# A change to a kernel

A Trainium2 kernel in Tile. Each change is traced through the code before it is run; then its result is given, and at the end why.

## The inputs

From the reference program:

~~~python
D_MODEL = 1024
BATCH = 1
SEQ = 512
DEPTH = 1
CHUNK = 64
Q_BLOCK = 128
SB_HEADS = 8
SB_HEAD_DIM = 64
SB_WIDTH = SB_HEADS * SB_HEAD_DIM
HG_HEADS = 4
HG_HEAD_DIM = 128
HG_WIDTH = HG_HEADS * HG_HEAD_DIM
N_BRANCH = 2
D_FF = 4 * D_MODEL
IN_COLS = 3 * SB_WIDTH + 4 * HG_WIDTH + N_BRANCH * D_MODEL
EPS = 1e-6
DEPTH_2 = 2
GRID_W = 64
CTX_LEN = 256
N_MIXERS = 2
N_A = (DEPTH_2 + 1) // 2
N_B = DEPTH_2 // 2
MLA_HEADS = 8
QK_NOPE = 128
QK_ROPE = 64
V_DIM = 128
QK_DIM = QK_NOPE + QK_ROPE
Q_LORA = 384
KV_LORA = 256
ROPE_THETA = 10000.0
GM_CHUNK = 128
GM_GROUPS = 8
GM_HALF = 2 * D_MODEL
GM_GROUP_DIM = GM_HALF // GM_GROUPS
FFN_HIDDEN = 4 * D_MODEL
N_MOD = 6
_drawn_inputs = setup_inputs
def setup_inputs(seed=0):
    out = dict(first_inputs(seed))
    for name, value in second_inputs(seed + 1).items():
        if name != "x":
            out[name + "_2"] = value
    return out
def setup_inputs(seed=0):
    import zlib
    import numpy as np
    out = dict(_drawn_inputs(seed))
    spreads = {}
    factors = {'b_gate': 6.064,
     'lb_logits': 2.766,
     'hg_norm_g': 3.349,
     'ctx_2': 4.913,
     'norm_mix_g_2': 3.259,
     'mla_q_a_norm_2': 8.0,
     'mla_kv_a_norm_2': 8.0,
     'mla_q_norm_2': 8.0,
     'mla_k_norm_2': 8.0,
     'gm_ln_g_2': 5.454,
     'gm_ln_b_2': 24.207,
     'gm_bs_2': 5.698,
     'norm_ffn_g_2': 4.561}
    for name, (base, spread) in spreads.items():
        noise = np.random.default_rng([zlib.crc32(name.encode()), seed]).standard_normal(out[name].shape)
        drawn = base * np.exp(spread * noise) if base else spread * noise
        out[name] = __import__('jax').numpy.asarray(drawn.astype(out[name].dtype))
    for name, factor in factors.items():
        out[name] = (out[name] * factor).astype(out[name].dtype)
    return out
~~~

## The kernel

This version passes the check below. Parts that the changes do not touch are left out, as marked.

~~~python
from contextlib import ExitStack, contextmanager
import numpy as np
import concourse.bass as bass
import concourse.tile as tile
from concourse import mybir
F32 = mybir.dt.float32
F32R = mybir.dt.float32r
BF16 = mybir.dt.bfloat16
U8 = mybir.dt.uint8
U32 = mybir.dt.uint32
I32 = mybir.dt.int32
AF = mybir.ActivationFunctionType
ALU = mybir.AluOpType
AX = mybir.AxisListType
PSUM = bass.MemoryType.PSUM
T = 512
TC = 256
EPS = 1e-6
ORDER = """
H0f0 S0f1 S0f2 S0f0 S0a S0z0 S0t0 S0z1 S0z2 S0t1 S0t2 S0z3 S0z4 S0t3 S0v0 H0f1 H0f2 S0t4 H0f3 S1f2 H0a H0c S1f1
S0z5 S0z6 H0b H0d H0e H0l7 H0l4 H0l1 S1f0 H0l5 H0l2 S0t5 S0t6 H0l0 H0l6 H0l3 S0z7 H0o H0p H0r S0t7 S0v1 S1a S1z0
S1t0 S1z1 S1t1 S1z2 S1t2 S1z3 S1t3 S1z4 S1z5 S1v0 S1t4 S1t5 H2f2 S1z6 S1z7 S2f0 S1t6 S2f1 S1t7 S2f2 S1v1 S2a
S2z0 S2t0 S3f1 S2z1 H1f1 S2z2 S2z3 S2t1 S2t2 S2t3 H1f0 S2z4 S2z5 S2v0 S2t4 S2t5 S2z6 S3f0 S2z7 H3f3 S2t6 H1f2
S2t7 H1f3 H1a H1c S2v1 H1b H1d H1e H1l7 S3f2 S3a H1l3 H2f3 S3z0 H1l2 S3t0 S3z1 H1l4 H1l6 S3z2 H3f0 H1l0 S3t1
S3t2 S3z3 S3t3 S3z4 S3v0 H1l5 S3z5 S3t4 H1l1 S3t5 S3z6 S3t6 H2f1 H1o H1p B4 S3z7 S3t7 H2f0 H2a H1r H2c H2b H2d
H2e H2l7 H2l4 S3v1 H3f2 A0 B5 H2l6 G0 H2l1 A1 H3f1 G1 H2l5 H3a H2l0 H2l3 H2l2 H3c H3b H3d H3e H3l3 H3l2 H3l7 A2
H3l1 H3l0 G2 H3l4 A3 H3l6 G3 H3l5 H3o A6 H2o A4 H2p G4 H3p H2r A5 G5 G6 B0 H3r M0 B7 A7 G7 B1 B3 M1 B2 M2 M3 M4
B6 M5 M6 M7
"""
TAGS = dict(sb=6, hg=16, gate=7)
LATER = (15, 32, 14, 26, 7, 26, 8, 29, 8, 40, 10, 31, 14, 40, 5, 29)
ADA = ((2, 2, 3, 4, 5, 6, 8, 8, 9, 9, 10, 11, 12, 13, 14, 15, 18, 19, 20, 21, 22, 23, 25, 26, 27, 28, 29, 30, 31, 32, 33, 34, 36, 37, 38, 39, 40, 41, 42, 43, 44, 45, 46, 47, 48, 50, 51, 51), (4, 5, 6, 7, 8, 9, 10, 11, 12, 13, 14, 15, 16, 17, 18, 19, 20, 21, 22, 23, 24, 25, 26, 27, 28, 29, 30, 31, 32, 33, 34, 35, 36, 37, 38, 39, 40, 41, 42, 43, 44, 45, 46, 47, 48, 49, 50, 51))
WARM = 9
FAST = (False, True)
MIXED = ("m0 m1 m2 p0 m3 p1 m4 p2 m5 p3 m6 m7", "m0 m1 p0 m2 p1 m3 m4 p2 m5 p3 m6 m7")
HALF = (slice(0, TC), slice(TC, T))
LEVELS = (64, 32, 16, 8, 4, 2, 1)
COLS = (
    ("g1", 8), ("bg", 16), ("lba", 4), ("lbb", 4), ("hgg", 4), ("g2", 8), ("gf", 8),
    ("ab0", 48), ("ab1", 48), ("nm0", 8), ("nm1", 8), ("nf0", 8), ("nf1", 8),
    ("qan", 3), ("kvan", 2), ("qnn", 1), ("qnp", 1), ("knn", 1), ("knp", 1), ("lng", 16), ("lnb", 16),
)
COL = {}
_at = 0
for _n, _w in COLS:
    COL[_n] = _at
    _at += _w
NCOL = _at
def cut(rs, c):
    return [(h[:, c], l[:, c]) for h, l in rs]
BANKS = dict(k="P", K="PO", q="P", Q="P", v="PO", t="O", a="O", w="P")
BEGIN = "a0 a1 z0 k0 k1 a2 k2 z2 q0 q1 z1 q2 n0 q3 v0 n1 Q2 Q0 K0 v1 K2 v2"
UNITS = ("s0 t0 s1 m0 v0* t1 v1* m1 v2* v3* p0 t2 v4* v5* K1* Q1* p1 o0 o1 o2 p2 o3",
# ... lines 54 to 56 left out
MAN = ""
TAIL = "t0 t1 t2 p0 p1 p2 w3"
ENG = dict(scale="P", kr="DP", kp="DP", pt="D", v="D", k="D", cos="P")
CTX = (20, 22, 25, 26, 27, 28, 30)
class Kernel:
    def __init__(self, ctx, tc, aps, tap=None):
        self.ctx, self.tc, self.nc, self.a = ctx, tc, tc.nc, aps
        self.tap = tap or (lambda *x: None)
    def S(self, n=T, dt=F32, name="t"):
        return self.sp.tile([128, n], dt, tag="s", name=name)
    def H(self, name="t"):
        return self.hp.tile([128, TC], F32, tag="h", name=name)
    def F(self, n=T, dt=F32, name="f", tag="f"):
        return self.fp.tile([128, n], dt, tag=tag, name=name, bufs=self.tags.get(tag))
    def P(self, name="ps"):
        return self.pp.tile([128, 512], F32, tag="ps", name=name)
    def O(self, name="po"):
        return self.pp.tile([128, 512], F32, tag="po", name=name)
    def Q(self, name="pq", tag="pq"):
        return self.pq.tile([128, 512], F32, tag=tag, name=name, bufs=self.banks[tag])
    @contextmanager
    def phase(self, name, banks, **tags):
        tc = self.tc
        with tc.tile_pool(name=f"f{name}", bufs=1, reuse_waits="tile") as self.fp, ExitStack() as es:
            self.tags, self.banks = tags, banks
            self.pq = es.enter_context(tc.tile_pool(name=f"q{name}", bufs=1, space=PSUM, reuse_waits="tile"))
            yield
    def col(self, name, i=0):
        c = COL[name] + i
        return self.cols[:, c:c + 1]
    def tt(self, out, a, b, op, eng=None):
        (eng or self.nc.vector).tensor_tensor(out=out, in0=a, in1=b, op=op)
    def stt(self, out, a, s, b, op0, op1, eng=None):
        (eng or self.nc.vector).scalar_tensor_tensor(out=out, in0=a, scalar=s, in1=b, op0=op0, op1=op1)
    def act(self, out, x, func, scale=1.0, bias=0.0, **k):
        self.nc.scalar.activation(out=out, in_=x, func=func, scale=scale, bias=bias, **k)
    def split_into(self, hi, lo, x, gain=None, eng=None):
        nc = self.nc
        if gain is None:
            nc.scalar.copy(hi, x)
            self.tt(lo, x, hi.bitcast(F32), ALU.subtract, eng)
        else:
            self.act(hi, x, AF.Copy, scale=gain)
            self.stt(lo, x, gain, hi.bitcast(F32), ALU.mult, ALU.subtract)
    def split(self, x, gain=None, n=T, tag=None, eng=None):
        if tag is None:
            hi, lo = self.S(n, F32R, "hi"), self.S(n, F32R, "lo")
        else:
            hi, lo = self.F(n, F32R, "hi", tag), self.F(n, F32R, "lo", tag)
        self.split_into(hi, lo, x, gain, eng)
        return hi, lo
    def wraw(self, src):
        n = src.shape[-1]
        raw = self.wp.tile([128, 1024], F32, tag="wr", name="wr")[:, :n]
        self.last_load = self.nc.sync.dma_start(raw, src)
        return raw
    def wload(self, src):
        n = src.shape[-1]
        raw = self.wraw(src)
        hi = self.wp.tile([128, 1024], F32R, tag="wh", name="wh")[:, :n]
        lo = self.wp.tile([128, 1024], F32R, tag="wl", name="wl")[:, :n]
        self.split_into(hi, lo, raw)
        return hi, lo
    def wkeep(self, src):
        raw, out = self.wraw(src), []
        for i in range(2):
            w = self.split(raw[:, 512 * i:512 * i + 512], tag="f")
            out += self.wsplit(w, 4)
        return out
    def wsplit(self, w, k, c=128):
        hi, lo = w
        return [(hi[:, i * c:(i + 1) * c], lo[:, i * c:(i + 1) * c]) for i in range(k)]
    def mm3(self, out, ls, rs, start=True, stop=True, **k):
        n = len(ls)
        for i, ((lh, ll), (rh, rl)) in enumerate(zip(ls, rs)):
            for j, (l, r) in enumerate(((lh, rh), (lh, rl), (ll, rh))):
                self.nc.tensor.matmul(out, l, r, start=start and i == j == 0, stop=stop and i == n - 1 and j == 2, **k)
                self.tick(out.shape[-1])
    def region(self):
        self.due, self.open = [], self.tc.manual_schedule(engines={mybir.EngineType.PE})
        self.open.__enter__()
    def region_end(self):
        while self.due:
            self.due.pop(0)[1]()
        self.open.__exit__(None, None, None)
        self.due = self.open = None
    def later(self, n, f):
        self.due.append([n, f])
    def tick(self, n):
        if self.due:
            for d in self.due:
                d[0] -= n / 256
            for d in [d for d in self.due if d[0] <= 0]:
                self.due.remove(d)
                d[1]()
    def soon(self):
        return self.tc.high_priority(offset=400)
    def mm(self, out, l, r, start=True, stop=True):
        self.nc.tensor.matmul(out, l, r, start=start, stop=stop)
    def recip(self, out, x):
        self.nc.vector.reciprocal(out=out, in_=x)
    class Sum:
        def __init__(self, k, n=T, gains=None):
            self.k, self.n, self.gains, self.acc = k, n, gains, []
# ... lines 161 to 174 left out
        def half(self, x, z, m):
            k, g = self.k, self.gains
            sq = k.H("sq")
            k.act(sq, x[:, HALF[z]], AF.Square)
            a = [y[:, HALF[z]] for y in self.acc]
            k.tt(a[0], a[0], sq, ALU.add)
            if g is not None:
                k.stt(a[1], sq, g[:, m, 1:2], a[1], ALU.mult, ALU.add)
        def collect(self, out, z):
            k, n = self.k, len(self.acc)
            for i, x in enumerate(self.acc):
                for t in range(2):
                    c = slice(TC * z + 128 * t, TC * z + 128 * t + 128)
                    r = k.ones[:, 0:2] if n == 1 else k.sel[:, 2 * i:2 * i + 2]
                    k.mm(out[:, 2 * t:2 * t + 2], x[:, c], r, i == t == 0, i == n - 1 and t == 1)
    def small(self, n=8, dt=F32, name="c"):
        return self.cp.tile([128, 16], dt, tag="c", name=name)[:, :n]
    def sums(self, acc, n=T, bank=None):
        ps = (bank or self.P)()
        for t in range(n // 128):
            self.mm(ps[:, 2 * t:2 * t + 2], acc[:, 128 * t:128 * t + 128], self.ones[:, 0:2])
        return ps[:, :n // 64]
    def rsqrt(self, out, x, d):
        v = self.nc.vector
        a = self.small(16, name="ra")[:, :x.shape[1]]
        v.tensor_scalar(out=a, in0=x, scalar1=1.0 / d, scalar2=EPS, op0=ALU.mult, op1=ALU.add)
        self.newton(out, a)
    def newton(self, out, a):
        b = self.small(16, name="rb")[:, :a.shape[1]]
        self.nc.vector.tensor_scalar(out=out.bitcast(I32), in0=a.bitcast(I32), scalar1=-0.5, scalar2=1597463007.0,
                                     op0=ALU.mult, op1=ALU.add)
        for _ in range(3):
            self.tt(b, out, out, ALU.mult)
            self.stt(b, b, -0.5, a, ALU.mult, ALU.mult)
            self.stt(out, b, 1.5, out, ALU.add, ALU.mult)
    def spread(self, c, n=T, bank=None, i=0):
        k = n // 128
        d = self.S(n, name="diag")
        self.tt(d.rearrange("p (k c) -> p k c", c=128), self.ident[:, None, :].to_broadcast([128, k, 128]),
                c.rearrange("p (k two) -> p k two", two=2)[:, :, i:i + 1].to_broadcast([128, k, 128]), ALU.mult)
        ps = (bank or self.P)()
        self.mm(ps[:, :n], self.ones, d)
        return ps[:, :n]
    def rstd(self, acc, d, n=T, bank=None):
        c = self.small()[:, :n // 64]
        self.rsqrt(c, self.sums(acc, n, bank), d)
        return self.spread(c, n, bank)
    def mod_gain(self, norm, m, which):
        o = self.kp.tile([128, 8], F32, tag=f"mg{self.uid}", name="mg")
        self.uid += 1
        sc = m[:, 8 * which:8 * which + 8]
        c = COL[norm]
        self.stt(o, sc, 1.0, self.cols[:, c:c + 8], ALU.add, ALU.mult)
        return o
    def first(self, ps, ws, xs):
        for c in HALF:
            todo = [(i, x, p, w) for i, x in enumerate(cut(xs, c)) for p, w in zip(ps, ws)]
            for i, x, p, w in sorted(todo, key=lambda t: ps.index(t[2])) if c is HALF[1] else todo:
                self.mm3(p[:, c], w[i:i + 1], [x], i == 0, i == len(xs) - 1)
        self.region_end()
    def down(self, srcs, rs, bank, residual, sums, done, whole=4, begun={}):
        for m in range(whole):
            ps = begun[m][0] if m in begun else bank()
            for i, src in enumerate(srcs[m] if m not in begun else ()):
                self.mm3(ps, self.wsplit(self.wload(src), 8), rs[8 * i:8 * i + 8], i == 0, i == len(srcs[m]) - 1)
            x = residual(m, ps, slice(0, T))
            sums.add(x, m)
        todo = [(m, i) for m in range(whole, 8) for i in range(len(srcs[m]))]
        when, self.edge = LATER[4 * self.edge:4 * self.edge + 4], self.edge + 1
        kept = {}
        self.region()
        for z, c in enumerate(HALF):
            cols = self.O()
            for m in range(whole, 8)[::1 - 2 * z]:
                ps = bank()[:, :TC]
                order = list(enumerate(srcs[m]))[::1 - 2 * z]
                for i, src in order:
                    if z == 0:
                        kept[m, i] = self.wkeep(src) if (m, i) != todo[-1] else self.wsplit(self.wload(src), 8)
                    self.mm3(ps, kept[m, i], cut(rs[8 * i:8 * i + 8], c), i == order[0][0], i == order[-1][0])
                last = m == (7 if z == 0 else whole)
                with self.soon():
                    x = residual(m, ps, c)
                    sums.half(x, z, m)
                if not last:
                    continue
                def norm(z=z, cols=cols, when=when):
                    with self.soon():
                        sums.collect(cols, z)
                        then = done(z, cols)
                        def spread():
                            with self.soon():
                                r = self.spread(then[0], TC, self.P, then[2])
                            then[1](r)
                        self.later(when[2 * z + 1], spread)
                self.later(when[2 * z], norm)
    def renorm(self, norm, m, which):
        state = []
        def done(z, cols):
            if not state:
                self.xs = [(self.S(T, F32R, "hl"), self.S(T, F32R, "hl")) for _ in range(8)]
                state.append(self.mod_gain(norm, m, which + 1))
            c = self.small()[:, :4]
            self.rsqrt(c, cols[:, :4], 1024)
            return (c, lambda r: self.modulate(self.xs, self.x, r, state[0], m[:, 8 * which:8 * which + 8], HALF[z]), 0)
        return done
    def modulate(self, out, xs, r, gains, shifts, c):
        for k in range(8):
            t = self.H("mod")
            self.stt(t, xs[k][:, c], gains[:, k:k + 1], r, ALU.mult, ALU.mult)
            hi, lo = (x[:, c] for x in out[k])
            if k % 2:
                self.act(t, t, AF.Identity, bias=shifts[:, k:k + 1])
                self.nc.scalar.copy(hi, t)
                self.tt(lo, t, hi.bitcast(F32), ALU.subtract, self.nc.gpsimd)
            else:
                self.act(hi, t, AF.Identity, bias=shifts[:, k:k + 1])
                self.stt(lo, t, shifts[:, k:k + 1], hi.bitcast(F32), ALU.add, ALU.subtract)
    def context(self):
        nc, a, mc = self.nc, self.a, self.m[2]
        cx, sc = [], self.Sum(self, TC)
        for k in range(8):
            x = self.F(TC, name="cx", tag="cx")
            nc.sync.dma_start(x, a["ctxT"][k])
            sc.add(x)
            cx.append(x)
        yield
        r = self.rstd(sc.acc[0], 1024, TC)
        xc = [(self.F(TC, F32R, "hl", "xc"), self.F(TC, F32R, "hl", "xc")) for _ in range(8)]
        self.modulate(xc, cx, r, self.mod_gain("nm0", mc, 1), mc[:, 0:8], slice(0, TC))
        yield
        hi, lo, pe = self.S(T, F32R, "ckv"), self.S(T, F32R, "ckv"), self.S(name="pe")
        raw, ss = [], self.Sum(self, TC)
        for i in range(2):
            ps = self.P()[:, :TC]
            self.mm3(ps, self.wsplit(self.wload(a["wkv_a"][i]), 8), xc)
            ss.add(ps)
            t = self.H("ckv")
            self.act(t, ps, AF.Copy, scale=self.col("kvan", i))
            raw.append(t)
            yield
        ps = self.P()[:, :TC]
        self.mm3(ps, self.wsplit(self.wload(a["wkv_a"][2]), 8), xc)
        self.act(pe[:, TC:], ps, AF.Square)
        self.act(pe[:, :TC], ps, AF.Copy, scale=self.col("knp"))
        yield
        r = self.rstd(ss.acc[0], 256, TC)
        c = []
        for i in range(2):
            self.tt(raw[i], raw[i], r, ALU.mult)
            self.split_into(hi[:, HALF[i]], lo[:, HALF[i]], raw[i])
            c.append((hi[:, HALF[i]], lo[:, HALF[i]]))
        self.ctx_kv = c, pe[:, :TC], pe[:, TC:]
    def ada_begin(self):
        nc, a = self.nc, self.a
        self.sc = []
        for i in range(2):
            t = self.F(1024, F32, "silu", "silu")
            nc.sync.dma_start(t, a["cc"][i:i + 1, :].to_broadcast([128, 1024]))
            for j in range(2):
                v = t[:, j * 512:(j + 1) * 512]
                s = self.S(name="sg")
                self.act(s, v, AF.Sigmoid)
                self.tt(v, v, s, ALU.mult)
            self.sc.append(t)
    def ada(self, layer, lo, hi):
        nc = self.nc
        for n in range(lo, hi):
            w = self.wp.tile([128, 1024], F32, tag="wr", name="ada")
            nc.sync.dma_start(w, self.a["ada"][layer, n])
            outs = [(self.m[layer], self.sc[0])]
            if layer == 0 and n < 16:
                outs.append((self.m[2], self.sc[1]))
            for m, s in outs:
                d = self.F(1024, BF16, "adaj", "adaj")
                nc.vector.scalar_tensor_tensor(out=d, in0=w, scalar=1.0, in1=s, op0=ALU.mult, op1=ALU.mult,
                                               accum_out=m[:, n:n + 1])
        c = COL[f"ab{layer}"]
        for m in ([self.m[0]] if layer == 0 else [self.m[1]]):
            self.tt(m[:, lo:hi], m[:, lo:hi], self.cols[:, c + lo:c + hi], ALU.add)
        if layer == 0 and lo < 16:
            h = min(hi, 16)
            self.tt(self.m[2][:, lo:h], self.m[2][:, lo:h], self.cols[:, c + lo:c + h], ALU.add)
    def block_sums(self, xs, eng=None):
        B = [[] for _ in range(7)]
        a0, a1 = HALF
        add, sub = ALU.add, ALU.subtract
        def step(k):
            x, y = (self.S(name="bx") for _ in range(2))
            for z, (h, l) in ((x, xs[k]), (y, xs[k + 4])):
                self.tt(z, h.bitcast(F32), l.bitcast(F32), add, eng)
            out = [(self.F(TC, F32R, "bh", "cb"), self.F(TC, F32R, "bl", "cb")) for _ in range(3)]
            out.append(tuple(z[:, a1] for z in xs[k]))
            t, u = (self.S(name="bt") for _ in range(2))
# ... lines 369 to 378 left out
    def seven(self, w, w_next, B, eng):
# ... lines 380 to 386 left out
        def pair(*parts):
            h, l = (self.wp.tile([128, 1024], F32R, tag=t, name=t) for t in ("wh", "wl"))
            for i, p in enumerate(parts):
                c = slice(512 * i, 512 * i + 512)
                self.split_into(h[:, c], l[:, c], p)
            return [self.wsplit((h[:, 512 * i:512 * i + 512], l[:, 512 * i:512 * i + 512]), 4) for i in range(len(parts))]
        self.tt(s3, a11, a21, sub, eng)
        self.tt(s1, a21, a22, add, eng)
# ... lines 395 to 402 left out
        u = [self.S(name="u") for _ in range(2)]
        k = dict(skip_group_check=True)
        self.mm3(x[:, a0], w11, B[0], True, True)
        nc.scalar.copy(p, x[:, a0])
        self.mm3(y[:, a1], w3, B[6], True, False)
        self.mm3(y[:, a0], w1, B[4], False, True)
        nc.scalar.copy(s, y)
        self.mm3(x[:, a1], w2, B[5], False, True, **k)
# ... lines 411 to 419 left out
        return u
    def mlp(self, w1, w2, xs, residual, scale=None, extra=None, down=None, halves=True, fast=None):
        step = [0]
        def tick():
            if extra:
                extra(step[0])
                step[0] += 1
# ... lines 427 to 450 left out
        def ff2(g, acts, tiles=range(8)):
            if g == 3 and down:
                self.down([[w2[g * 8 + m]] for m in range(8)], acts, self.Q, residual, *down)
                return
            for m in tiles:
                w = self.wload(w2[g * 8 + m])
                ps = self.Q()
                self.mm3(ps, self.wsplit(w, 8), acts)
                x = residual(m, ps, slice(0, T))
                if g == 3:
                    self.nc.sync.dma_start(self.a["out"][m], x)
                tick()
        def ff1_fast(g, j, r):
            u = self.seven(w1[g * 8 + j], w1[g * 8 + j + 4], B, fast)
            for i in (1, 0):
                self.stt(u[i], u[i], 0.0, u[i], ALU.max, ALU.mult)
                r[j + 4 * i] = self.split(u[i], tag="f")
                tick()
        if fast:
            B, sums = self.block_sums(xs)
            late = []
            acts = ff1(0, lambda j: late.append(sums(j - 3)) if 3 <= j < 7 else None)
            for f in late:
                f()
            for g in range(3):
                nx = [None] * 8
                for what in (MIXED[0] if g == 0 else MIXED[1]).split():
                    i = int(what[1])
                    if what[0] == "p":
# ... lines 480 to 490 left out
    def run(self):
        nc, tc, ctx, a = self.nc, self.tc, self.ctx, self.a
        self.uid, self.edge, self.due = 0, 0, None
        self.kp = kp = ctx.enter_context(tc.tile_pool(name="const", bufs=1))
        self.wp = ctx.enter_context(tc.tile_pool(name="w", bufs=3))
        self.sp = ctx.enter_context(tc.tile_pool(name="s", bufs=30))
        self.cp = ctx.enter_context(tc.tile_pool(name="c", bufs=12))
        self.dp = ctx.enter_context(tc.tile_pool(name="d", bufs=1, space=bass.MemoryType.DRAM))
        self.pp = ctx.enter_context(tc.tile_pool(name="ps", bufs=2, space=PSUM))
        self.cols = kp.tile([128, NCOL], F32, tag="cols", name="cols")
        self.ones = kp.tile([128, 128], F32, tag="ones", name="ones")
        nc.vector.memset(self.ones, 1.0)
        self.eps = kp.tile([128, 1], F32, tag="eps", name="eps")
        nc.vector.memset(self.eps, EPS)
        self.ident = kp.tile([128, 128], F32, tag="ident", name="ident")
        self.sel = kp.tile([128, 8], F32, tag="sel", name="sel")
        self.m = m0, m1, mc = [kp.tile([128, 48], F32, tag=f"m{i}", name="m") for i in range(3)]
        with self.phase("a", dict(wT=3, o=1), xs=16, qv=8, hm=2, rs=1, lb=1, **TAGS):
            self.mixer_one()
        self.hp = ctx.enter_context(tc.tile_pool(name="h", bufs=6))
        with self.phase("b", dict(pq=4), f=32, relu=2, silu=2, adaj=1, cx=8, xc=16):
            self.mlp_one()
        with self.phase("c", dict(pl=2, pc=1, o=1), cs=2, pe0=1, kd=1, ckv0=4, v=13, qpe=4, qn=5, k=16, pt=4,
                        pr=4, sm=6, rq=2):
            self.mla(m0, mc)
        with self.phase("d", dict(pq=4), f=34, relu=3, silu=2, adaj=1):
            self.mla_out(m0)
            self.tap("x2", self.x)
            self.modulated_mlp(0, m0)
        self.tap("x3", self.x)
        with self.phase("e", dict(pq=4), f=44, big=3, st=4, mv=4, rv=4, b=2):
            self.gmlp(m1)
        self.tap("x4", self.x)
        with self.phase("f", dict(pq=4), f=32, relu=4, cb=24):
            self.modulated_mlp(1, m1)
    def mlp_one(self):
        nc, a, h = self.nc, self.a, self.x
        xs = [self.split(h[m], self.col("g2", m)) for m in range(8)]
        self.tap("h", h)
        ssq, r2 = self.ss, []
        def scale():
            if not r2:
                r = self.S(name="rstd")
                nc.scalar.copy(r, self.rstd(ssq.acc[0], 1024))
                r2.append(r)
            return r2[0]
        self.ada_begin()
        g2 = self.kp.tile([128, 16], F32, tag="g2", name="g2").rearrange("p (k two) -> p k two", two=2)
        nc.vector.memset(g2[:, :, 0:1], 1.0)
        gf = self.cols[:, COL["gf"]:COL["gf"] + 8].unsqueeze(2)
        self.tt(g2[:, :, 1:2], gf, gf, ALU.mult)
        m0 = self.m[0]
        def residual(m, ps, c):
            self.tt(h[m][:, c], h[m][:, c], ps, ALU.add)
            return h[m]
        ctx = self.context()
        def extra(i):
            for n in range(48):
                if ADA[0][n] == i:
                    self.ada(0, n, n + 1)
            if i in CTX:
                next(ctx, None)
        self.c1 = self.kp.tile([128, 8], F32, tag="c1", name="c1")
        gs = self.kp.tile([128, 8], F32, tag="gh", name="gh")
        def done(z, cols):
            if z == 0:
                self.xs = [(self.S(T, F32R, "hl"), self.S(T, F32R, "hl")) for _ in range(8)]
                self.tt(gs, self.mod_gain("nm0", m0, 1), self.cols[:, COL["gf"]:COL["gf"] + 8], ALU.mult)
            a, e, v = self.small(4), self.small(4), self.nc.vector
            v.tensor_scalar(out=a, in0=cols[:, :4], scalar1=1.0 / 1024, scalar2=None, op0=ALU.mult)
            a1, a2 = (a.rearrange("p (t two) -> p t two", two=2)[:, :, i:i + 1] for i in range(2))
            v.tensor_scalar(out=a1, in0=a1, scalar1=EPS, scalar2=None, op0=ALU.add)
            self.stt(a2, a1, EPS, a2, ALU.mult, ALU.add)
            self.newton(e, a)
            v.tensor_copy(out=self.c1[:, 4 * z:4 * z + 4], in_=e)
            return e, lambda r: self.modulate(self.xs, h, r, gs, m0[:, 0:8], HALF[z]), 1
        self.h = h
        self.mlp(a["ff1"], a["ff2"], xs, residual, scale, extra,
                 (self.Sum(self, gains=g2), done), False)
        self.tap("h2", h)
    def mixer_one(self):
# ... lines 572 to 574 left out
        for m in (0, 4, 8):
            parts[m] = [self.wp.tile([128, 1024], d, tag=t, name=t) for t, d in (("wr", F32), ("wh", F32R), ("wl", F32R))]
            ws[m] = parts[m][1:]
        x = [self.S(name="x") for _ in range(8)]
        with tc.manual_schedule(engines={mybir.EngineType.SP}):
            nc.sync.dma_start(self.cols, a["cols"])
            for k in range(8):
                c = slice(128 * k, 128 * k + 256)
                nc.sync.dma_start(x[k], a["xT"][k])
                for m, (raw, _, _) in parts.items() if k % 2 == 0 else ():
                    nc.sync.dma_start(raw[:, c], a["w_in"][m][:, c])
            nc.sync.dma_start(self.ident, a["ident"])
        ps = self.O()
        for _ in range(WARM):
# ... lines 589 to 601 left out
        def norm():
            if not state:
                state["r"] = self.S(name="rstd")
                nc.scalar.copy(state["r"], self.rstd(ssq.acc[0], 1024, bank=self.O))
            return state["r"]
        def feat(m, name="u", tag="f"):
            ps = pre.pop(m, None)
            if ps is None:
                w = self.wload(a["w_in"][m])
                ps = self.P()
                self.mm3(ps, self.wsplit(w, 8), xs)
            t = self.F(name=name, tag=tag)
            self.tt(t, ps, norm(), ALU.mult)
            return t
# ... lines 616 to 628 left out
        def gate(b, m):
            t = gates[b, m] = feat(28 + 8 * b + m, "gate", "gate")
            self.act(t, t, AF.Sigmoid, bias=self.col("bg", 8 * b + m))
# ... lines 632 to 697 left out
        def turn(h, i):
            if i == 0:
                bank = [self.Q("wT", "wT") for _ in range(3)]
                s["wT"] = [bank[0], bank[1], bank[2], bank[1][:, 384:]]
            b = s["b", h, i]
            for j in range(i + 1):
                nc.tensor.transpose(s["wT"][j][:, 128 * (i - j):128 * (i - j) + 128], b[:, 128 * j:128 * j + 128],
                                    self.ident)
# ... lines 706 to 721 left out
        def qkv(i):
            s[i] = feat(4 * i + p, "qkv", "sb")
# ... lines 724 to 747 left out
        ca, cb = (self.cols[:, COL[n]:COL[n] + 4] for n in ("lba", "lbb"))
# ... lines 749 to 758 left out
    def hgrn(self, h, do, feat, out):
        nc, lb, oml, masks, reset, s = self.nc, self.lb, self.oml, self.masks, self.reset, {}
        C3 = lambda x: x.rearrange("p (c t) -> p c t", t=128)
        def fiqg(i):
            s[i] = feat(12 + 4 * i + h, "fiqg", "hg")
# ... lines 764 to 795 left out
        def edges():
            q, k, b = s[2], s["k"], s["b"]
            eb = self.F(name="eb", tag="hg")
            self.act(eb, b, AF.Exp)
            qe = self.F(name="qe", tag="hg")
            self.tt(qe, q, eb, ALU.mult)
            d = self.F(name="d", tag="hg")
            b3 = C3(b)
            self.tt(C3(d), b3[:, :, 127:128].to_broadcast([128, 4, 128]), b3, ALU.subtract)
            self.act(d, d, AF.Exp)
            self.tt(d, d, k, ALU.mult)
            s.update(eb=eb, qe=qe, d=d)
        def turn():
            d = s["d"]
            kt = self.O("kt")
            for j in range(3):
                nc.tensor.transpose(kt[:, 128 * j:128 * j + 128], d[:, 128 * j:128 * j + 128], self.ident)
            kd = self.F(name="kd", tag="hg")
            nc.scalar.copy(kd[:, :384], kt[:, :384])
            s["kd"] = kd
        def states():
            kd, v, eb = s["kd"], s["v"], s["eb"]
            sp = self.O("sp")
            for j in range(3):
                self.mm(sp[:, 128 * j:128 * j + 128], kd[:, 128 * j:128 * j + 128], v[j])
            st = self.F(name="st", tag="hg")
            nc.scalar.copy(st[:, 0:128], sp[:, 0:128])
            for j in range(1, 3):
                self.stt(st[:, 128 * j:128 * j + 128], st[:, 128 * j - 128:128 * j], eb[:, 128 * j + 127:128 * j + 128],
                         sp[:, 128 * j:128 * j + 128], ALU.mult, ALU.add)
            sT = self.F(name="sT", tag="hg")
            nc.gpsimd.memset(sT, 0.0)
            s.update(st=st, sT=sT)
        def level(l):
            q, k, b, sT = s[2], s["k"], s["b"], s["sT"]
            ps = self.O("sc")
            if l < 7:
                w = LEVELS[l]
                x = self.F(name="x", tag="hg")
                B = lambda y: y.rearrange("p (c t) -> p c t", t=2 * w)
                ref = B(b)[:, :, w - 1:w].to_broadcast([128, T // (2 * w), w])
                self.tt(B(x)[:, :, 0:w], ref, B(b)[:, :, 0:w], ALU.subtract, nc.gpsimd)
                self.tt(B(x)[:, :, w:], B(b)[:, :, w:], ref, ALU.subtract, nc.gpsimd)
                self.act(x, x, AF.Exp)
                self.tt(B(x)[:, :, 0:w], B(x)[:, :, 0:w], B(k)[:, :, 0:w], ALU.mult)
                self.tt(B(x)[:, :, w:], B(x)[:, :, w:], B(q)[:, :, w:], ALU.mult)
                ls = rs = x
            else:
                ls, rs = k, q
            for j in range(4):
                c = slice(128 * j, 128 * j + 128)
                self.mm(ps[:, c], ls[:, c], rs[:, c])
            nc.vector.copy_predicated(C3(sT), masks[l], C3(ps))
        def output():
            v, sT, st, qe = (s[i] for i in ("v", "sT", "st", "qe"))
            o = self.O("o")
            for j in range(4):
                c = slice(128 * j, 128 * j + 128)
                self.mm(o[:, c], v[j], sT[:, c], stop=j == 0)
                if j:
                    self.mm(o[:, c], st[:, 128 * j - 128:128 * j], qe[:, c], start=False)
            self.tap(f"ohr{h}", [o])
            ss = self.Sum(self)
# ... lines 859 to 862 left out
        def norm():
            c = s["c"] = self.small()
            self.rsqrt(c, self.sums(s["ss"], T, self.O), 128)
        def gated():
            oo = s["oo"]
            self.tt(oo, oo, self.spread(s["c"], T, self.O), ALU.mult)
            self.tt(oo, oo, s[3], ALU.mult)
            self.tap(f"ohg{h}", [oo])
            out[h] = oo
        n = f"H{h}"
        for i in range(4):
            do[f"{n}f{i}"] = lambda i=i: fiqg(i)
        for x, f in zip("acbdeopr", (gates, decay, edges, turn, states, output, norm, gated)):
            do[n + x] = f
        for l in range(8):
            do[f"{n}l{l}"] = lambda l=l: level(l)
    def residual(self, m, ps, gate, c):
        self.stt(self.x[m][:, c], ps, gate, self.x[m][:, c], ALU.mult, ALU.add)
        return self.x[m]
    def modulated_mlp(self, layer, m):
        nc, a = self.nc, self.a
        xs = self.xs
        if layer == 0:
            self.ada_begin()
        def residual(i, ps, c):
            return self.residual(i, ps, m[:, 40 + i:41 + i], c)
        def extra(i):
            for n in range(48):
                if layer == 0 and ADA[1][n] == i:
                    self.ada(1, n, n + 1)
        self.mlp(a["f1"][layer], a["f2"][layer], xs, residual, None, extra,
                 (self.Sum(self), self.renorm("nm1", self.m[1], 0)) if layer == 0 else None, fast=FAST[layer] and nc.vector)
    def mla(self, m, mc):
        nc, a = self.nc, self.a
        xs = self.xs
        self.saved = self.dp.tile([8, 128, T], F32, tag="saved", name="saved")
        cos, sin = self.F(name="cos", tag="cs"), self.F(name="sin", tag="cs")
        nc.sync.dma_start(cos, a["cos"])
        nc.sync.dma_start(sin, a["sin"])
        sel = self.sel
        swap = [(i + 16) % 32 for i in range(32)]
        used = {}
        def bank(kind):
            b = BANKS[kind]
            used["b" + kind] = n = used.get("b" + kind, -1) + 1
            return dict(P=self.P, O=self.O)[b[n % len(b)]]()
        def eng(kind):
            e = ENG[kind]
            used[kind] = n = used.get(kind, -1) + 1
            return dict(P=nc.gpsimd, D=nc.vector)[e[n % len(e)]]
        def rope(x):
            s = self.S(name="rot")
            nc.vector.stream_shuffle(s, x, swap)
            self.tt(s, s, sin, ALU.mult, nc.gpsimd)
            self.tt(x, x, cos, ALU.mult, eng("cos"))
            self.tt(x, x, s, ALU.add)
        pq = [self.Q("pl", "pl"), self.Q("pl", "pl"), self.Q("pc", "pc")]
        self.first(pq, [self.wsplit(self.wload(a["wkv_a"][i]), 8) for i in range(3)], xs)
        r = self.spread(self.c1)
        for k in range(8):
            self.stt(self.h[k], self.h[k], self.col("gf", k), r, ALU.mult, ALU.mult)
            nc.sync.dma_start(self.saved[k], self.h[k])
        self.tap("y1", self.h)
        del self.h, self.x
        NS = (T, TC)
        c, ss = [], self.Sum(self)
        for i in range(2):
            ss.add(pq[i])
            c.append(self.split(pq[i], self.col("kvan", i), tag="ckv0"))
        pe, pe2 = self.F(name="pe", tag="pe0"), self.S(name="pe2")
        self.act(pe2, pq[2], AF.Square)
        self.act(pe, pq[2], AF.Copy, scale=self.col("knp"))
        kv = [(c, pe), self.ctx_kv[:2]]
        rk, rk2, spe = (self.kp.tile([128, 12], F32, tag=n, name=n) for n in ("rk", "rk2", "spe"))
        rcq = self.kp.tile([128, 8], F32, tag="rcq", name="rcq")
        rb = rcq.rearrange("p (t two) -> p t two", two=2)[:, :, 0:1].to_broadcast([128, 4, 2])
        cq, sqq = [], self.Sum(self)
        def latent(i):
            ps = bank("a")
            self.mm3(ps, self.wsplit(self.wload(a["wq_a"][i]), 8), xs)
            sqq.add(ps)
            cq.append(self.split(ps, self.col("qan", i)))
            if i == 2:
                xs.clear()
        def query_settle():
            self.rsqrt(rcq, self.sums(sqq.acc[0], T), 384)
        kd = self.F(768, name="kd", tag="kd")
        def settle():
            nc.vector.memset(rk, 1.0)
            self.rsqrt(rk[:, :8], self.sums(ss.acc[0], T), 256)
            self.tt(rk2, rk, rk, ALU.mult)
            ps = self.P()
            for t in range(6):
                x = pe2[:, 128 * t:128 * t + 128] if t < 4 else self.ctx_kv[2][:, 128 * (t - 4):128 * (t - 4) + 128]
                self.mm(ps[:, 2 * t:2 * t + 2], x, sel[:, 6:8])
            nc.vector.tensor_copy(out=spe, in_=ps[:, :12])
            rope(pe)
        def turn_rot():
            for z in range(2):
                ps = self.O(name="pT")[:, :NS[z]]
                for t in range(NS[z] // 128):
                    nc.tensor.transpose(ps[:, 128 * t:128 * t + 128], kv[z][1][:, 128 * t:128 * t + 128], self.ident)
                nc.scalar.copy(kd[:, T * z:T * z + NS[z]], ps)
        self.o = []
        H = lambda x: x.rearrange("p (h c) -> p h c", h=2)
        B = lambda x: x.rearrange("p (j c) -> p j c", c=128)
# ... lines 969 to 1005 left out
        def key_turn(w, i):
            w.k[i] = []
            for src, gain in ((w.kr, self.col("knn")), (w.kp, None)):
                ps = bank("K")
                for j in range(4):
                    n = 2 * j + i if i < 2 else 2 * (4 + j % 2) + j // 2
                    nc.tensor.transpose(ps[:, 128 * j:128 * j + 128], B(src[n // 4])[:, n % 4], self.ident)
                w.k[i].append(self.split(ps, gain, tag="k", eng=None if gain is not None else eng("k")))
        def queries(w, t):
            if t == 0:
                w.wq = [self.wload(a["wq"][w.p][:, :768]), self.wload(a["wq"][w.p][:, 768:])]
                w.qr = [self.S(name="qr") for _ in range(3)]
            ps = bank("q")[:, :384]
            tt = slice(128 * t, 128 * t + 128)
            for k in range(3):
                g, s = w.wq[k // 2], slice(384 * (k % 2), 384 * (k % 2) + 384)
                self.mm3(ps, [(cq[k][0][:, tt], cq[k][1][:, tt])], [(g[0][:, s], g[1][:, s])], k == 0, k == 2)
            nc.scalar.copy(w.qr[t // 2][:, 256 * (t % 2):256 * (t % 2) + 256], ps[:, :256])
            nc.scalar.copy(w.qr[2][:, tt], ps[:, 256:])
# ... lines 1025 to 1074 left out
            def __init__(u, w, h, half):
                u.w, u.h, u.half = w, h, half
                u.probs = []
            def scores(u, i):
                w, h = u.w, u.h
                t = 2 * u.half + i
                tt = slice(128 * t, 128 * t + 128)
                if i == 0:
                    u.pc, u.pl = self.Q("pc", "pc"), []
                ps = self.Q("pl", "pl")
                u.pl.append(ps)
                q, qpe = [x[:, tt] for x in w.qn[h]], w.qpe[h][:, tt]
                for out, k, r in ((ps, *w.k[h]), (H(u.pc)[:, i], *[[H(y)[:, h] for y in x] for x in w.k[2]])):
                    for j, (x, y) in enumerate(((q[0], k[0]), (q[0], k[1]), (q[1], k[0]), (qpe, r[0]), (qpe, r[1]))):
                        self.mm(out, x, y, j == 0, j == 4)
# ... lines 1090 to 1105 left out
            def turn(u, j):
                if j == 0:
                    u.pt = []
                ps = bank("t")
                for b in range(2):
                    for i in range(2):
                        at = 256 * b + 128 * i
                        nc.tensor.transpose(ps[:, at:at + 128],
                                            u.probs[i][:, 128 * (2 * j + b):128 * (2 * j + b) + 128], self.ident)
                u.pt.append(self.split(ps, tag="pt", eng=eng("pt")))
# ... lines 1116 to 1134 left out
        os, self.begun = [], {}
        def early_split(i):
            os.append(self.split(self.o[i]))
        def early(i):
            m, g = divmod(i, 2)
            if g == 0:
                self.begun[m] = bank("w"), self.wsplit(self.wload(a["wo"][m]), 8)
            ps, w = self.begun[m]
            self.mm3(ps, w[3 * g:3 * g + 3], os[3 * g:3 * g + 3], g == 0, False)
        def do(seq, now, nxt, u, last):
            for x in seq:
# ... lines 1146 to 1158 left out
                elif w:
                    dict(k=lambda: keys(w, i), n=lambda: (key_norm, query_norm)[i](w), K=lambda: key_turn(w, i),
                         q=lambda: queries(w, i), Q=lambda: query_turn(w, i), v=lambda: values(w, i))[n]()
        begin, units = BEGIN.split(), [x.split() for x in UNITS]
        with self.tc.manual_schedule(engines={dict(P=mybir.EngineType.PE, A=mybir.EngineType.Activation, D=mybir.EngineType.DVE, O=mybir.EngineType.Pool)[x] for x in MAN}) if MAN else ExitStack():
            do(begin, None, pairs[0], None, None)
            last = None
            for p, w in enumerate(pairs):
                for i in range(4):
                    u = Unit(w, i // 2, i % 2)
                    do([x for x in units[i] if p or x[:2] not in begin or not x[2:]], w, pairs[p + 1] if p < 3 else None, u, last)
                    last = u
            do(TAIL.split(), pairs[3], None, None, last)
    def mla_out(self, m):
        nc = self.nc
        o = [None] * 8
        for i in (6, 7, 0, 1, 2, 3, 4, 5):
            o[i] = self.split(self.o[i], tag="f")
        self.x = []
        for i in range(8):
            x = self.S(name="x")
            nc.sync.dma_start(x, self.saved[i])
            self.x.append(x)
        for k, (ps, w) in self.begun.items():
            self.mm3(ps, w[6:], o[6:], False)
        self.down([[self.a["wo"][i]] for i in range(8)], o, self.Q,
                  lambda i, ps, c: self.residual(i, ps, m[:, 16 + i:17 + i], c), self.Sum(self), self.renorm("nf0", m, 3),
                  begun=self.begun)
    def gmlp(self, m):
        nc, a = self.nc, self.a
        xs = self.xs
        ws = self.F(1024, name="ws", tag="big")
        nc.sync.dma_start(ws, a["gws"])
        bs = self.F(1024, name="bs", tag="big")
        nc.sync.dma_start(bs, a["gbs"].to_broadcast([128, 1024]))
        rs = self.F(1024, name="rs", tag="big")
        v = [[None] * 4 for _ in range(4)]
        st = [self.F(24, name="st", tag="st") for t in range(4)]
        for n in range(4):
            ps = [self.Q() for _ in range(4)]
            wv = {}
            for kp, ts in (((0, (0, 1)), (1, (0, 1)), (2, (0, 1)), (0, (2, 3)), (1, (2, 3)), (2, (2, 3)), (3, range(4))) if n == 0
                           else [(kp, range(4)) for kp in range(4)]):
                if kp not in wv:
                    wv[kp] = self.wload(a["gw_v"][n, kp])
                hi, lo = wv[kp]
                for t in ts:
                    for i in range(2):
                        if n == 0 and kp == 3 and t == 3 and i == 1:
                            self.region_end()
                        xh, xl = xs[2 * kp + i]
                        c = slice(128 * t, 128 * t + 128)
                        self.mm3(ps[t], [(xh[:, c], xl[:, c])],
                                 [(hi[:, 512 * i:512 * i + 512], lo[:, 512 * i:512 * i + 512])],
                                 start=kp == 0 and i == 0, stop=kp == 3 and i == 1)
            for t in range(4):
                v[t][n] = self.F(name="v")
                self.act(v[t][n], ps[t], AF.Gelu)
                nc.vector.bn_stats(out=st[t][:, 6 * n:6 * n + 6], in_=v[t][n])
        for t in range(4):
            mv = self.F(2, name="mv", tag="mv")
            nc.vector.bn_aggr(out=mv, in_=st[t])
            s = self.F(2, name="rv", tag="rv")
            self.rsqrt(s[:, 0:1], mv[:, 1:2], 1)
            for n in range(4):
                nc.vector.tensor_scalar(out=v[t][n], in0=v[t][n], scalar1=mv[:, 0:1], scalar2=s[:, 0:1],
                                        op0=ALU.subtract, op1=ALU.mult)
        for i in range(2):
            ps = self.P()
            self.mm(ps, self.ones, ws[:, 512 * i:512 * i + 512])
            nc.scalar.copy(rs[:, 512 * i:512 * i + 512], ps)
        um = []
        for c in range(16):
            w = self.wload(a["gw_u"][c])
            ps = self.P()
            self.mm3(ps, self.wsplit(w, 8), xs)
            u = self.S(name="gu")
            self.act(u, ps, AF.Gelu)
            g = c // 2
            gs = slice(128 * g, 128 * g + 128)
            pm = self.Q()
            for t in range(4):
                self.mm(pm[:, 128 * t:128 * t + 128], v[t][c // 4][:, 128 * (c % 4):128 * (c % 4) + 128], ws[:, gs])
            b = self.F(128, name="b", tag="b")
            self.stt(b, rs[:, gs], self.col("lnb", c), bs[:, gs], ALU.mult, ALU.add)
            t = self.S(name="mx")
            t3, p3 = (y.rearrange("p (n q) -> p n q", q=128) for y in (t, pm))
            self.stt(t3, p3, self.col("lng", c), b[:, None, :].to_broadcast([128, 4, 128]), ALU.mult, ALU.add)
            self.tt(u, u, t, ALU.mult)
            self.tap(f"um{c}", [u])
            um.append(self.split(u, tag="f"))
        self.down([[a["gw_o"][i, g] for g in range(2)] for i in range(8)], um, self.Q,
                  lambda i, ps, c: self.residual(i, ps, m[:, 16 + i:17 + i], c), self.Sum(self),
                  self.renorm("nf1", m, 3), 6)
def _stat(w):
    k, m = w.shape
    return w.reshape(k // 128, 128, m // 128, 128).transpose(2, 1, 0, 3).reshape(m // 128, 128, k)
def _mov(w):
    k, n = w.shape
    return w.reshape(k // 256, 2, 128, n // 512, 512).transpose(3, 0, 2, 1, 4).reshape(n // 512, k // 256, 128, 1024)
def _down(w):
    return w.reshape(4, 8, 128, 8, 128).transpose(0, 3, 2, 1, 4).reshape(32, 128, 1024)
def _rope():
    half = 32
    inv = (np.float32(10000.0) ** (-np.arange(0, half, 2, dtype=np.float32) / np.float32(half))).astype(np.float32)
    row = np.repeat(np.arange(T // 64, dtype=np.float32), 64)
    col = np.tile(np.arange(64, dtype=np.float32), T // 64)
    ar, ac = row[:, None] * inv, col[:, None] * inv
    ang = np.concatenate([ar, ar, ac, ac], axis=1)
    sign = np.where((np.arange(64) // 16) % 2 == 0, -1.0, 1.0).astype(np.float32)
    return np.tile(np.cos(ang).T, (2, 1)), np.tile((np.sin(ang) * sign).T, (2, 1))
def layout(i):
# ... lines 1271 to 1276 left out
    d["cc"] = np.stack([i["c_2"][0], i["c_ctx_2"]])
    d["ada"] = i["ada_w_2"].transpose(0, 2, 1).reshape(2, 48, 128, 1024)
    d["wq_a"] = _stat(i["mla_wq_a_2"][0])
    wkv = i["mla_wkv_a_2"][0]
# ... lines 1281 to 1297 left out
    vec = dict(g1=i["norm1_g"][0], bg=i["b_gate"][0], lba=lb[0], lbb=lb[1], hgg=i["hg_norm_g"][0],
               g2=i["norm2_g"][0], gf=i["final_g"], ab0=i["ada_b_2"][0], ab1=i["ada_b_2"][1],
               nm0=i["norm_mix_g_2"][0], nm1=i["norm_mix_g_2"][1], nf0=i["norm_ffn_g_2"][0],
               nf1=i["norm_ffn_g_2"][1], qan=i["mla_q_a_norm_2"][0], kvan=i["mla_kv_a_norm_2"][0],
               qnn=qn[:128], qnp=np.tile(qn[128:], 2), knn=kn[:128], knp=np.tile(kn[128:], 2),
               lng=i["gm_ln_g_2"][0], lnb=i["gm_ln_b_2"][0])
# ... lines 1304 to 1313 left out
def kernel(**inputs):
    import concourse.bacc as bacc
    from concourse.bass_utils import run_bass_kernel_spmd
    nc = bacc.Bacc("TRN2", target_bir_lowering=False, num_devices=1)
    arrays = {f"in_{n}": x for n, x in layout({n: np.asarray(x) for n, x in inputs.items()}).items()}
    aps = {n[3:]: nc.dram_tensor(n, x.shape, mybir.dt.from_np(x.dtype), kind="ExternalInput").ap()
           for n, x in arrays.items()}
    aps["out"] = nc.dram_tensor("out_T", (8, 128, T), F32, kind="ExternalOutput").ap()
# ... lines 1322 to 1327 left out
~~~

## The check

Each version is built for the chip and then run in the instruction-level simulator with its race detector on. The run must end, and the outputs must be finite and agree with the reference within bounds. A version can fail by a data race, a semaphore race, a deadlock, NaN or inf, wrong values, a read of memory that it has not written, or a refusal by the build. The simulator fills memory that was never written with NaN and refuses most reads of bytes that still belong to an earlier tile. Tile gives a tile its slot at its first write; tiles of one tag take their slots in the order in which the code first writes them, while other ready work may be reordered; a deadlock over slots is found when the kernel is built. The race detector takes semaphore waits and drains, with what follows from them, as order. Queue order serves between TensorE's matmuls and transposes, except in the row-tile case below; on another engine it does not order a compute instruction's write after an earlier compute instruction's read, whatever the distance. It also counts as data races, when nothing orders them, two engines on one PSUM bank and 32-partition quadrant, reads included; two matmuls from different row tiles of one tiling mode into one bank and quadrant; and two Pool instructions in which different Q7 cores both read or both write the same 16 partitions, the cores being counted from each operand's start partition. A wait on an engine's compute instruction covers its earlier compute instructions. Most reads of SBUF or PSUM bytes last written under another tensor's name are refused, padding included.

## Change 1, to the kernel above

~~~diff
--- before.py
+++ after.py
@@ -29,9 +29,9 @@
 """
 TAGS = dict(sb=6, hg=16, gate=7)
 LATER = (15, 32, 14, 26, 7, 26, 8, 29, 8, 40, 10, 31, 14, 40, 5, 29)
-ADA = ((2, 2, 3, 4, 5, 6, 8, 8, 9, 9, 10, 11, 12, 13, 14, 15, 18, 19, 20, 21, 22, 23, 25, 26, 27, 28, 29, 30, 31, 32, 33, 34, 36, 37, 38, 39, 40, 41, 42, 43, 44, 45, 46, 47, 48, 50, 51, 51), (4, 5, 6, 7, 8, 9, 10, 11, 12, 13, 14, 15, 16, 17, 18, 19, 20, 21, 22, 23, 24, 25, 26, 27, 28, 29, 30, 31, 32, 33, 34, 35, 36, 37, 38, 39, 40, 41, 42, 43, 44, 45, 46, 47, 48, 49, 50, 51))
+ADA = ((2, 2, 3, 4, 5, 6, 8, 8, 9, 9, 10, 11, 12, 13, 14, 15, 18, 19, 20, 21, 22, 23, 25, 26, 27, 28, 29, 30, 31, 32, 33, 34, 36, 37, 38, 39, 40, 41, 42, 43, 44, 45, 46, 47, 48, 50, 51, 51), (9, 11, 13, 15, 17, 19, 21, 23, 25, 27, 29, 31, 33, 35, 37, 39, 41, 43, 45, 47, 49, 51, 53, 55))
 WARM = 9
-FAST = (False, True)
+FAST = (True, True)
 MIXED = ("m0 m1 m2 p0 m3 p1 m4 p2 m5 p3 m6 m7", "m0 m1 p0 m2 p1 m3 m4 p2 m5 p3 m6 m7")
 HALF = (slice(0, TC), slice(TC, T))
 LEVELS = (64, 32, 16, 8, 4, 2, 1)
@@ -337,6 +337,11 @@
                 self.act(s, v, AF.Sigmoid)
                 self.tt(v, v, s, ALU.mult)
             self.sc.append(t)
+        self.silu = self.dp.tile([1, 1024], F32, tag="silu", name="silu")
+        nc.sync.dma_start(self.silu, self.sc[0][0:1, :])
+    def ada_again(self):
+        self.sc = [self.F(1024, F32, "silu", "silu")]
+        self.nc.sync.dma_start(self.sc[0], self.silu.to_broadcast([128, 1024]))
     def ada(self, layer, lo, hi):
         nc = self.nc
         for n in range(lo, hi):
@@ -513,12 +518,12 @@
         with self.phase("c", dict(pl=2, pc=1, o=1), cs=2, pe0=1, kd=1, ckv0=4, v=13, qpe=4, qn=5, k=16, pt=4,
                         pr=4, sm=6, rq=2):
             self.mla(m0, mc)
-        with self.phase("d", dict(pq=4), f=34, relu=3, silu=2, adaj=1):
+        with self.phase("d", dict(pq=4), f=32, relu=3, cb=24, silu=1, adaj=1):
             self.mla_out(m0)
             self.tap("x2", self.x)
             self.modulated_mlp(0, m0)
         self.tap("x3", self.x)
-        with self.phase("e", dict(pq=4), f=44, big=3, st=4, mv=4, rv=4, b=2):
+        with self.phase("e", dict(pq=4), f=40, big=3, st=4, mv=4, rv=4, b=2, silu=1, adaj=1):
             self.gmlp(m1)
         self.tap("x4", self.x)
         with self.phase("f", dict(pq=4), f=32, relu=4, cb=24):
@@ -883,11 +888,11 @@
         nc, a = self.nc, self.a
         xs = self.xs
         if layer == 0:
-            self.ada_begin()
+            self.ada_again()
         def residual(i, ps, c):
             return self.residual(i, ps, m[:, 40 + i:41 + i], c)
         def extra(i):
-            for n in range(48):
+            for n in range(len(ADA[1])):
                 if layer == 0 and ADA[1][n] == i:
                     self.ada(1, n, n + 1)
         self.mlp(a["f1"][layer], a["f2"][layer], xs, residual, None, extra,
@@ -1227,8 +1232,13 @@
             ps = self.P()
             self.mm(ps, self.ones, ws[:, 512 * i:512 * i + 512])
             nc.scalar.copy(rs[:, 512 * i:512 * i + 512], ps)
+        self.ada_again()
         um = []
+        todo = list(range(len(ADA[1]), 48))
         for c in range(16):
+            for n in todo[:2 if c % 2 else 1]:
+                self.ada(1, n, n + 1)
+            del todo[:2 if c % 2 else 1]
             w = self.wload(a["gw_u"][c])
             ps = self.P()
             self.mm3(ps, self.wsplit(w, 8), xs)
~~~

### Trace

**1. The hunks, in order.**
- `ADA[1]` shrinks from 48 entries to 24 (9, 11, … 55). `FAST` becomes `(True, True)`, so layer 0 uses `block_sums` and `seven`.
- `ada_begin` adds a DRAM tile `self.silu` [1,1024] and one store. The new `ada_again` loads one `silu` tile of 4 KiB.
- Phase d: `f` 34→32, new `cb=24`, `silu` 2→1.
- Phase e: `f` 44→40, new `silu=1` and `adaj=1`.
- `modulated_mlp` calls `ada_again`, and its loop runs over `len(ADA[1])`.
- `gmlp` calls `ada_again`, then runs `ada(1, n, n + 1)` for n = 24..47 inside the loop over c.

**2. Are all 48 columns of `m[1]` made before use?** If `ff1(0)` ticks 8 times (its lines are left out), it gives indices 0..7. Each of three trips then has 8 ticks from `ff1_fast` (4 j × 2) and 8 from `ff2`, for 8 + 48 = 56 ticks, 0..55. The last entry, 55, yields n = 23. The layer 0 `renorm("nm1", self.m[1], 0)` needs columns 0..15, and gmlp's residual needs 16..23. In gmlp, `todo` is 24..47: c=0 takes 24, c=1 takes 25 and 26, and c=15 takes 46 and 47. Eight ones and eight twos make 24. `renorm("nf1", m, 3)` reads 24..39 and the last MLP reads 40..47, all traced later. This closes on that count.

**3. Who writes `self.silu` before it is read?** `nc.sync.dma_start(self.silu, self.sc[0][0:1, :])` follows both `self.tt(v, v, s, ALU.mult)` halves, so row 0 holds the finished product. Every partition holds the same row, because `cc` was broadcast. The two later loads read the same DRAM tile under the same name. The Trainium skill's DMA page says that two DMAs on one queue are not ordered and that a completion semaphore is needed. Tile tracks this read after write on a pool tile and makes that wait. Layer 1 uses only `self.sc[0]`, since `if layer == 0 and n < 16` guards `self.sc[1]`. Both DMAs are F32 to F32, legal on the sync queue. Closed.

**4. Does phase d fit?** Per partition, with a `relu` tile of R bytes (its allocation is left out): after the change 32×2048 + 3R + 24×1024 + 4096 + 2048 = 96256 + 3R. Passing phase b is 32×2048 + 2R + 2×4096 + 2048 + 8×1024 + 16×1024 = 100352 + 2R. Phase d is no larger when R ≤ 4096, which covers a tile of 512 or 1024 F32. The outer pools are the same. No space fault is shown.

**5. Does phase e fit?** Four fewer `f` tiles save 8192 bytes; `silu` adds 4096 and `adaj` 2048. The phase shrinks by 2048 bytes.

**6. Are 32 `f` slots enough in phase d?** `mla_out` splits eight outputs: 16 tiles. In `down` with `whole=4` and one source per m, `todo` is (4,0)..(7,0). The last entry uses `wload`, so three `wkeep` calls take 3×4 = 12. The peak is 28. In the fast MLP, two generations of activations are 16 + 16 = 32, as in phase f. Its final `down` holds 16 + 12 = 28. Phase b also runs a `down` with `f=32`. Closed.

**7. Do `cb` and `s` hold for layer 0?** Each `block_sums` step allocates `range(3)` pairs of `cb`, 6 tiles; four steps would make 24, as phase f has. The `s` pool holds 8 x and 16 xs tiles, leaving 6 of 30, the same as layer 1. The inner lines of `seven` are left out and are not judged.

**8. Are 40 `f` slots enough in phase e?** First trips: `v[t][n] = self.F(name="v")` takes the default tag `f`, 16 tiles. At c=0, `um.append(self.split(u, tag="f"))` adds 2, total 18. At c=7 there are 16 um tiles, and v columns n=1..3 may still be live (12): 28. At c=15 there are 32 um tiles and 4 v tiles: 36. The loop over c gets through. After it, all v tiles can be released and 32 um tiles remain.

**9. What does gmlp's `down` add?** It is called with `whole` = 6 and two sources per m, so `todo` = (6,0), (6,1), (7,0), (7,1). In z=0, `kept[m, i] = self.wkeep(src) if (m, i) != todo[-1]` runs for the first three. Each `wkeep` calls `self.split(..., tag="f")` twice, 4 tiles of `f`. Occupancy: 32 → 36 after (6,0) → 40 after (6,1) → (7,0) would need 44. The old constant was 44, exactly 32 + 12; the new one is 40.

**10. Can any of the 40 be freed before (7,0) is written?** The um tiles are `rs`. Both halves read them: z=0 reads `cut(rs[8 * i:8 * i + 8], HALF[0])` and z=1 reads the other half of the same tiles. In z=1 the order is (7,1), (7,0), (6,1), (6,0), so um[8..15] are first read in their second half at (7,1) and um[0..7] at (7,0). The kept weights of (6,0) and (6,1) are also read again in z=1. No release of any of the 40 can come before matmuls of z=1.

**11. Could those z=1 matmuls run early?** `self.region()` enters `manual_schedule(engines={PE})`, so TensorE keeps code order. The z=0 matmuls of (7,0) precede all of z=1 and read the weights that have no slot. Also, z=1's own (7,0) product reads those weights. Writing `kept[7,0]` waits for a release by z=1, and z=1 stands behind the matmul waiting for `kept[7,0]`: a cycle. Even free order would not break it for um[0..7], whose second-half uses at m=7 need the same weights.

**12. Does another request draw from `f` or relieve it?** `ada` uses `adaj`, `silu` and `wr`; `bs` and `rs` use `big`. Neither adds to `f` nor frees it. No hunk alters `down` or `wkeep`.

**13. Weighing.** The ada bookkeeping, the DRAM round trip and the phase d slots close on the printed lines. The phase e slot shortage is certain on every schedule: 44 live `f` tiles against 40 slots. The forecast is a deadlock over slots, found when the kernel is built, at the third `wkeep` of gmlp's `down`.

Verdict before the run: it deadlocks (chance of passing: 4 in 100).

### Result

The version deadlocked.

~~~text
DeadlockException: Deadlock detected!
Tile hi_16671 (needed by I-16673, InstTensorCopy from kernel.py::96) is waiting for a slot of tag 'f' of pool 'fe' (bufs=40); all of that tag's slots are held by hi_15379, hi_15436, hi_15488, hi_15545, hi_15597, hi_15654, hi_15706, hi_15763, hi_15815, hi_15872, hi_15924, hi_15981, hi_16033, hi_16090, hi_16142, hi_16199, hi_16598, hi_16602, hi_16632, hi_16636, lo_15380, lo_15437, lo_15489, lo_15546, lo_15598, lo_15655, lo_15707, lo_15764, lo_15816, lo_15873, lo_15925, lo_15982, lo_16034, lo_16091, lo_16143, lo_16200, lo_16599, lo_16603, lo_16633, lo_16637.
Tile wh_16943 (needed by I-16945, InstTensorCopy from kernel.py::96) is waiting for a slot of tag 'wh' (without tag= or offset=, a tile's tag is its name) of pool 'w' (bufs=3); all of that tag's slots are held by wh_16705, wh_16931, wh_16937.
Tile wr_17229 (needed by I-17230, InstDMACopy from kernel.py::111) is waiting for a slot of tag 'wr' (without tag= or offset=, a tile's tag is its name) of pool 'w' (bufs=3); all of that tag's slots are held by wr_16669, wr_16941, wr_17169.
If the tiles on a line above must be live at the same time, raise bufs= for their tag or give some of them another tag.
  line 1332, in kernel: with tile.TileContext(nc, schedule_with_timeline_sim=True) as tc, ExitStack() as ctx:
~~~

## Trying a fix

Steps 9 to 11 found it: `hi_16671`, written at line 96 in `split_into`, is the first tile of the third `wkeep`, and the 40 holders are 32 um tiles plus eight kept ones. `f=40` set it off. A repair that still keeps all these weights must house four more tiles' bytes; `big` is idle by then.

~~~diff
--- before.py
+++ after.py
@@ -251,5 +251,8 @@
                 for i, src in order:
                     if z == 0:
-                        kept[m, i] = self.wkeep(src) if (m, i) != todo[-1] else self.wsplit(self.wload(src), 8)
+                        if "big" in self.tags and (m, i) == todo[-2]:
+                            kept[m, i] = self.wsplit(self.split(self.wraw(src), n=1024, tag="big"), 8)
+                        else:
+                            kept[m, i] = self.wkeep(src) if (m, i) != todo[-1] else self.wsplit(self.wload(src), 8)
                     self.mm3(ps, kept[m, i], cut(rs[8 * i:8 * i + 8], c), i == order[0][0], i == order[-1][0])
                 last = m == (7 if z == 0 else whole)
~~~

Demand on `f` becomes 32 + 8 = 40. The weights of (7,0) take two of the three `big` slots, whose `ws`, `bs` and `rs` end with c=15, ahead of the region, so no cycle remains. No pool grows, whereas `f=44` would add 8192 bytes to a nearly full phase. Only phase e has `big`. Remaining risks are faults hidden behind this one: left-out allocations, and accuracy of the fast path in layer 0. Chance of passing: 77 in 100.

The patched version passed the check.

The pass confirms that 40 `f` slots suffice once the (7,0) weights sit in two `big` tiles; the patched version was not run on a chip. The patch cures the fault and keeps the whole change. "Nearly full" rests partly on left-out allocations. By count, `whole` 7 would also fit (32 + 4 tiles; it was not run), with `LATER` retimed: 14 + 40 exceeds 48 ticks.

## Why change 1 failed

The rule comes from the message: when all of its tag's slots are held, a tile waits until an earlier one of its tag is released, so a tag's `bufs` must cover all its tiles that are live together. Before the change, `f=44` did so, exactly. The waits on `wh` and `wr` are likely later loads queued behind the first one.

On a chip. The build stops while the instructions are being ordered, so no program exists and nothing reaches a chip.

The trace in hindsight. The forecast of a deadlock was right, and steps 9 to 11 decided it. Steps 2, 4, 6 and 7 rested partly on left-out lines of `mlp`, `block_sums` and `seven` and on left-out allocations. The patched version keeps the `ADA` split, the `silu` round trip and the phase d sizes, so its pass settles those doubts for the simulator. No second fault showed.

To carry over. When a change lowers a tag's `bufs`, adds tiles to the tag or keeps them longer, count that tag's live tiles through every helper called in the phase, each to its last use; here `down` keeps `wkeep` tiles for a second half beside the inputs.
